# A change to a kernel

A Trainium2 kernel in raw Bass for eight cores. Each change is traced through the code before it is run; then its result is given, and at the end why.

## The inputs

From the reference program:

~~~python
D_MODEL = 1024
BATCH = 8
SEQ = 4096
DEPTH = 1
CHUNK = 64
SUB = 16
N_SUB = CHUNK // SUB
HG_DK = 128
HG_HEADS = D_MODEL // HG_DK
HG_DV = D_MODEL // HG_HEADS
HG_WIDTH = HG_HEADS * HG_DK
HG_VWIDTH = HG_HEADS * HG_DV
CONV_WIDTH = D_MODEL
CONV_TAPS = 31
FFN_HIDDEN = -(-8 * D_MODEL // (3 * 256)) * 256
DEEPNORM_ALPHA = (2 * DEPTH) ** 0.25
DEEPNORM_BETA = (8 * DEPTH) ** -0.25
LN_EPS = 1e-5
IN_WIDTH = 2 * HG_WIDTH + 2 * HG_VWIDTH + 2 * CONV_WIDTH + 2 * D_MODEL
IN_SPLITS = [HG_WIDTH,
             2 * HG_WIDTH,
             2 * HG_WIDTH + HG_VWIDTH,
             2 * HG_WIDTH + 2 * HG_VWIDTH,
             2 * HG_WIDTH + 2 * HG_VWIDTH + CONV_WIDTH,
             2 * HG_WIDTH + 2 * HG_VWIDTH + 2 * CONV_WIDTH,
             2 * HG_WIDTH + 2 * HG_VWIDTH + 2 * CONV_WIDTH + D_MODEL]
kernel_name = "hgrn2_conformer_conv_gated_hybrid"
def setup_inputs(seed: int = 0) -> dict:
    key = jax.random.key(seed)
    ks = jax.random.split(key, 20)
    f32 = jnp.float32
    def nrm(k, shape, scale):
        return jax.random.normal(k, shape, f32) * scale
    return {
        "x": jax.random.normal(ks[0], (BATCH, SEQ, D_MODEL), f32),
        "w_in": nrm(ks[1], (DEPTH, D_MODEL, IN_WIDTH), D_MODEL ** -0.5),
        "lb_param": nrm(ks[2], (DEPTH + 1, HG_WIDTH), 0.1),
        "hg_norm_g": 1.0 + nrm(ks[3], (DEPTH, HG_DV), 0.01),
        "w_hg_out": nrm(ks[4], (DEPTH, HG_VWIDTH, D_MODEL), HG_VWIDTH ** -0.5),
        "conv_w": nrm(ks[5], (DEPTH, CONV_TAPS, CONV_WIDTH), CONV_TAPS ** -0.5),
        "conv_b": nrm(ks[6], (DEPTH, CONV_WIDTH), 0.01),
        "conv_ln_g": 1.0 + nrm(ks[7], (DEPTH, CONV_WIDTH), 0.01),
        "conv_ln_b": nrm(ks[8], (DEPTH, CONV_WIDTH), 0.01),
        "w_conv_out": nrm(ks[9], (DEPTH, CONV_WIDTH, D_MODEL), CONV_WIDTH ** -0.5),
        "w_out": nrm(ks[10], (DEPTH, D_MODEL, D_MODEL), D_MODEL ** -0.5 * DEEPNORM_BETA),
        "ln1_g": 1.0 + nrm(ks[11], (DEPTH, D_MODEL), 0.01),
        "ln1_b": nrm(ks[12], (DEPTH, D_MODEL), 0.01),
        "w_ffn_in": nrm(ks[13], (DEPTH, D_MODEL, 2 * FFN_HIDDEN), D_MODEL ** -0.5),
        "w_ffn_out": nrm(ks[14], (DEPTH, FFN_HIDDEN, D_MODEL), FFN_HIDDEN ** -0.5 * DEEPNORM_BETA),
        "ln2_g": 1.0 + nrm(ks[15], (DEPTH, D_MODEL), 0.01),
        "ln2_b": nrm(ks[16], (DEPTH, D_MODEL), 0.01),
    }
~~~

## The kernel

This version passes the check below.

~~~python
import numpy as np
from contextlib import ExitStack
import concourse.bass as bass
import concourse.mybir as mybir
from concourse.bass_utils import run_bass_kernel_spmd
F32 = mybir.dt.float32
BF16 = mybir.dt.bfloat16
AF = mybir.ActivationFunctionType
ALU = mybir.AluOpType
D = 1024
NH = 8
FFN = 2816
NJJ = FFN // 128
TAPS = 31
IN_W = 8192
ALPHA = 2.0 ** 0.25
LN_EPS = 1e-5
RMS_EPS = LN_EPS * 128.0
N_CORES = 8
SEQ = 4096
TS = 512
NST = SEQ // TS
GRAN = 256
ACT_SETS = {AF.Tanh: "A", AF.Silu: "A", AF.Ln: "B", AF.Exp: "B", AF.Sigmoid: "C"}
XLAT = 0.40
ACT_PEN = 2.6
DMA_RATE = 220000.0
class Prog:
    ENGS = ("pe", "act", "dve", "pool", "sp")
    SAME_SYNC = ("act", "dve", "pool")
    def __init__(self):
        self.ops = []
        self.lastw = {}
        self.readers = {}
        self.dsem_count = {}
        self.dsem_last = {}
        self.epoch = 0
    def add(self, eng, fn, reads=(), writes=(), dsem=None, dur=0.3, lat=0.0, tbl=None, nbytes=0, after=()):
        i = len(self.ops)
        deps = set(after)
        for r in reads:
            w = self.lastw.get(r)
            if w is not None:
                deps.add(w)
        for w_ in writes:
            lw = self.lastw.get(w_)
            if lw is not None:
                deps.add(lw)
            deps.update(self.readers.get(w_, ()))
        for r in reads:
            self.readers.setdefault(r, []).append(i)
        for w_ in writes:
            self.lastw[w_] = i
            self.readers[w_] = []
        deps.discard(i)
        op = dict(eng=eng, fn=fn, deps=deps, dsem=dsem, sig=False, dval=None, ep=self.epoch,
                  dur=dur, lat=lat, tbl=tbl, nbytes=nbytes)
        if dsem is not None:
            if dsem in self.dsem_last:
                deps.add(self.dsem_last[dsem])
            self.dsem_last[dsem] = i
            self.dsem_count[dsem] = self.dsem_count.get(dsem, 0) + 16
            op["dval"] = self.dsem_count[dsem]
        self.ops.append(op)
        return i
    def list_schedule(self):
        ops = self.ops
        n = len(ops)
        body = [i for i in range(n) if ops[i]["fn"] is not None]
        tailops = [i for i in range(n) if ops[i]["fn"] is None]
        succ = [[] for _ in range(n)]
        indeg = [0] * n
        for i in body:
            for d in ops[i]["deps"]:
                succ[d].append(i)
                indeg[i] += 1
        blev = [0.0] * n
        for i in reversed(body):
            m = 0.0
            for j in succ[i]:
                if blev[j] > m:
                    m = blev[j]
            op = ops[i]
            blev[i] = m + op["dur"] + op["lat"] + op["nbytes"] / DMA_RATE
        ready_t = [0.0] * n
        finish = [0.0] * n
        eng_free = {e: 0.0 for e in self.ENGS}
        dma_free = 0.0
        cur_tbl = None
        ready = {e: [] for e in self.ENGS}
        for i in body:
            if indeg[i] == 0:
                ready[ops[i]["eng"]].append(i)
        order = []
        left = len(body)
        while left:
            best = None
            for e in self.ENGS:
                lst = ready[e]
                if not lst:
                    continue
                t_e = max(eng_free[e], min([ready_t[i] for i in lst]))
                if best is None or t_e < best[0]:
                    best = (t_e, e)
            t_e, e = best
            lst = ready[e]
            cands = [i for i in lst if ready_t[i] <= t_e + 1e-9]
            if e == "act":
                i = max(cands, key=lambda q: (blev[q] - (ACT_PEN if (ops[q]["tbl"] not in (None, cur_tbl)) else 0.0), -q))
            else:
                i = max(cands, key=lambda q: (blev[q], -q))
            lst.remove(i)
            op = ops[i]
            dur = op["dur"]
            if e == "act" and op["tbl"] is not None and op["tbl"] != cur_tbl:
                dur += 1.3
                cur_tbl = op["tbl"]
            eng_free[e] = t_e + dur
            if op["dsem"] is not None:
                dma_free = max(dma_free, t_e + dur) + op["nbytes"] / DMA_RATE
                finish[i] = dma_free + op["lat"]
            else:
                finish[i] = t_e + dur + op["lat"]
            order.append(i)
            left -= 1
            for j in succ[i]:
                indeg[j] -= 1
                lat = 0.0 if ops[j]["eng"] == e and op["dsem"] is None else XLAT
                if finish[i] + lat > ready_t[j]:
                    ready_t[j] = finish[i] + lat
                if indeg[j] == 0:
                    ready[ops[j]["eng"]].append(j)
        order += tailops
        remap = {old: new for new, old in enumerate(order)}
        newops = [ops[i] for i in order]
        for op in newops:
            op["deps"] = {remap[d] for d in op["deps"]}
        self.ops = newops
        self.est_makespan = max(finish) if finish else 0.0
    def finalize(self):
        ops = self.ops
        for op in ops:
            keep = set()
            latest = {}
            for d in op["deps"]:
                dop = ops[d]
                if dop["dsem"] is not None:
                    keep.add(d)
                elif dop["eng"] != op["eng"] or op["eng"] in self.SAME_SYNC:
                    if d > latest.get(dop["eng"], -1):
                        latest[dop["eng"]] = d
            for d in latest.values():
                ops[d]["sig"] = True
                keep.add(d)
            op["deps"] = keep
        cnt = {}
        for op in ops:
            if op["dsem"] is None and op["sig"]:
                k = (op["eng"], op["ep"])
                cnt[k] = cnt.get(k, 0) + 1
                op["sval"] = cnt[k]
        self.max_sval = max(cnt.values()) if cnt else 0
        waited = {e: {} for e in self.ENGS}
        for op in ops:
            need = {}
            for d in op["deps"]:
                dop = ops[d]
                if dop["dsem"] is not None:
                    key, val = ("d", dop["dsem"]), dop["dval"]
                else:
                    key, val = ("e", (dop["eng"], dop["ep"])), dop["sval"]
                if val > need.get(key, 0):
                    need[key] = val
            w = waited[op["eng"]]
            waits = []
            for key, val in need.items():
                if val > w.get(key, 0):
                    w[key] = val
                    waits.append((key, val))
            op["waits"] = waits
    def emit(self, block, esems, dsems):
        handles = {"pe": block.tensor, "act": block.scalar, "dve": block.vector,
                   "pool": block.gpsimd, "sp": block.sync}
        for ename in self.ENGS:
            myops = [op for op in self.ops if op["eng"] == ename]
            if not myops:
                continue
            def body(eng, myops=myops, ename=ename):
                for op in myops:
                    for (kind, k), val in op["waits"]:
                        eng.wait_ge(dsems[k] if kind == "d" else esems[k], val)
                    if op["fn"] is None:
                        continue
                    inst = op["fn"](eng)
                    if op["dsem"] is not None:
                        inst.then_inc(dsems[op["dsem"]], 16)
                    elif op["sig"]:
                        inst.then_inc(esems[(ename, op["ep"])], 1)
            handles[ename](body)
class V:
    def __init__(self, ap, k):
        self.ap = ap
        self.k = k
    def r(self, pat, **kw):
        return V(self.ap.rearrange(pat, **kw), self.k)
    def bc(self, axis, shape):
        return V(self.ap.unsqueeze(axis).broadcast_to(shape), self.k)
class Tl:
    def __init__(self, nc, name, base, off, shape, dt):
        assert off % GRAN == 0
        self.esz = 4 if dt == F32 else 2
        n = 1
        for s in shape:
            n *= s
        self.bytes = n * self.esz
        self.off = off
        self.h = nc.alloc_sbuf_tensor_at("sb_" + name, [128] + list(shape), dt, offset=base + off)
        self.idx = np.arange(n).reshape(shape)
        self.cache = {}
    def __getitem__(self, sl):
        if not isinstance(sl, tuple):
            sl = (sl,)
        tag = str(sl)
        if tag not in self.cache:
            e = (self.off + self.idx[sl].ravel() * self.esz) // GRAN
            self.cache[tag] = [("m", int(g)) for g in np.unique(e)]
        return V(self.h[(slice(None),) + sl], self.cache[tag])
    def all(self):
        return self[tuple(slice(None) for _ in self.idx.shape)]
def fsz(ap):
    n = 1
    for d in ap.shape[1:]:
        n *= d
    return n
NPP = 64
NCST = 128 + 4 + TS
def build_nc():
    nc = bass.Bass("TRN2", target_bir_lowering=False)
    def din(name, shape):
        return nc.dram_tensor(name, shape, F32, kind="ExternalInput").ap()
    x_d = din("x", [SEQ, D])
    xt_d = din("xt", [NST, 128, 8 * TS])
    w1_d = din("w1", [NH, 6, 128, 1024])
    tp_d = din("tp", [8, 4, 128, 2048])
    wm_d = din("wm", [8, 128, 4 * 1024])
    wo_d = din("w_out", [D, D])
    f1_d = din("wf1", [NJJ, 128, 2048])
    f2_d = din("w_ffn_out", [FFN, D])
    pp_d = din("pp", [128, NPP])
    lnp_d = din("lnp", [128, 4, D])
    cst_d = din("cst", [128, NCST])
    out_d = nc.dram_tensor("out", [SEQ, D], F32, kind="ExternalOutput").ap()
    yD = nc.dram_tensor("yD", [8, 128, SEQ], F32, kind="Internal").ap()
    onD = nc.dram_tensor("onD", [128, NH, SEQ], BF16, kind="Internal").ap()
    mxD = nc.dram_tensor("mxD", [NST, 128, 8, TS], BF16, kind="Internal").ap()
    f1D = nc.dram_tensor("f1D", [NJJ, 128, 2048], BF16, kind="Internal").ap()
    P = Prog()
    es = ExitStack()
    with es:
        base = (nc.sbuf_base + 255) // 256 * 256
        room = nc.sbuf_usable_end - base
        K = 1024
        def tile(name, off, shape, dt):
            t = Tl(nc, name, base, int(off), shape, dt)
            assert t.off + t.bytes <= room, (name, t.off + t.bytes, room)
            return t
        class Bump:
            def __init__(self, at, end):
                self.at, self.end = int(at), int(end)
            def __call__(self, name, shape, dt):
                t = tile(name, self.at, shape, dt)
                self.at += (t.bytes + GRAN - 1) // GRAN * GRAN
                assert self.at <= self.end, (name, self.at, self.end)
                return t
        top = room // GRAN * GRAN
        c = Bump(0, 7 * K)
        identB = c("identB", [128], BF16)
        ones128 = c("ones128", [128], BF16)
        ones1024 = c("ones1024", [128], BF16)
        cst = c("cst", [NCST], F32)
        pp = c("pp", [NPP], F32)
        lbt = c("lbt", [4, NH], F32)
        st6 = [c(f"st{i}", [12], F32) for i in range(2)]
        mvs = [c(f"mv{i}", [2], F32) for i in range(2)]
        lgs = [c(f"lg{i}", [1], F32) for i in range(2)]
        rss = [c(f"rs{i}", [1], F32) for i in range(2)]
        mask = cst[0:128]
        e_rms = cst[128:129]
        e_ln = cst[129:130]
        e_ln4 = cst[130:131]
        scanmask = cst[132:132 + TS]
        xT = tile("xT", 7 * K, [NST, 8, TS], BF16)
        b = Bump(71 * K, top)
        NW = 10
        Wr = [b(f"W{i}", [8, 128], BF16) for i in range(NW)]
        Tp = [b(f"Tp{i}", [8, 2, 128], BF16) for i in range(4)]
        U2 = b("U2", [32, 129], BF16)
        Y2 = b("Y2", [32, 128], F32)
        YT = [b(f"YT{i}", [1024], F32) for i in range(4)]
        conv_end = b.at
        F = [[b(f"F{i}_{p}", [TS], F32) for i in range(4)] for p in range(2)]
        Qp = [b(f"Qp{p}", [4, 128], BF16) for p in range(2)]
        Qx = [b(f"Qx{p}", [4, 64], BF16) for p in range(2)]
        Kb = [b(f"Kb{p}", [4, 192], BF16) for p in range(2)]
        K2 = [b(f"Kc{p}", [4, 128], BF16) for p in range(2)]
        og = [b(f"og{p}", [TS], BF16) for p in range(2)]
        vt = [b(f"vt{p}", [4, 128], BF16) for p in range(2)]
        Kt = [b(f"Kt{p}", [4, 128], BF16) for p in range(2)]
        Tb = [b(f"Tb{p}", [4, 128], BF16) for p in range(2)]
        Eb = [b(f"Eb{p}", [4], F32) for p in range(2)]
        Am = [b(f"Am{p}", [4, 128], BF16) for p in range(2)]
        osq = [b(f"osq{p}", [TS], BF16) for p in range(2)]
        rso = [b(f"rso{p}", [TS], F32) for p in range(2)]
        onb = [b(f"onb{p}", [TS], BF16) for p in range(4)]
        sgl = [b(f"sgl{p}", [TS], F32) for p in range(2)]
        ub = [b(f"ub{p}", [TS], BF16) for p in range(2)]
        NY = 11
        b2 = Bump(Tp[0].off, conv_end)
        yr = [b2(f"y{i}", [TS], F32) for i in range(NY)]
        cbf = [b2(f"cbf{i}", [TS], BF16) for i in range(2)]
        csq = [b2(f"csq{i}", [TS], BF16) for i in range(2)]
        cmean = b2("cmean", [TS], F32)
        cvar = b2("cvar", [TS], F32)
        cmsq = b2("cmsq", [TS], F32)
        un = [b2(f"un{i}", [8, TS], BF16) for i in range(2)]
        on = b2("on", [8, TS], BF16)
        wj = [tile(f"wj{i}", 71 * K + i * 8 * K, [4, 8, 128], BF16) for i in range(2)]
        b2 = Bump(conv_end, top)
        wj += [b2(f"wj{i}", [4, 8, 128], BF16) for i in range(2, 8)]
        mix = [b2(f"mix{i}", [TS], BF16) for i in range(4)]
        sab = [[b2(f"sab{i}_{q}", [TS], F32) for q in range(2)] for i in range(2)]
        wout = tile("wout", 7 * K, [8, D], BF16)
        wf2 = tile("wf2", 23 * K, [NJJ, D], BF16)
        lnt = tile("lnt", 71 * K, [4, D], F32)
        R = [tile(f"R{i}", Tp[0].off + i * 4 * K, [D], F32) for i in range(4)]
        mxi = [tile(f"mxi{i}", Tp[0].off + 16 * K + i * 8 * K, [8, TS], BF16) for i in range(2)]
        NF = 6
        f1r = [tile(f"f1r{i}", Tp[0].off + 32 * K + i * 4 * K, [2, 8, 128], BF16) for i in range(NF)]
        b3 = Bump(conv_end, top)
        actb = b3("actb", [NJJ, TS], BF16)
        hT = [b3(f"hT{i}", [8, TS], BF16) for i in range(2)]
        R += [b3(f"R{i}", [D], F32) for i in range(4, 8)]
        hb = [b3(f"hb{i}", [D], BF16) for i in range(2)]
        sg3 = [tile(f"sg{i}", 67 * K + i * 2 * K, [TS], F32) for i in range(2)]
        sg3 += [tile(f"sg{i}", 83 * K + i * 2 * K, [TS], F32) for i in range(2, 4)]
        psb = [es.enter_context(nc.psum_tensor(f"psb{i}", [128, 512], F32)) for i in range(8)]
        NEP = 8
        esems = {(e, ep): es.enter_context(nc.semaphore(f"s_{e}_{ep}"))
                 for e in ("pe", "act", "dve", "pool") for ep in range(NEP)}
        block = es.enter_context(nc.Block())
        def ks(*vs):
            out = []
            for v in vs:
                out += v.k
            return out
        def mm(out, lhsT, rhs, start, stop):
            o, l, r = out.ap, lhsT.ap, rhs.ap
            return P.add("pe", lambda e: e.matmul(o, lhsT=l, rhs=r, start=start, stop=stop), ks(lhsT, rhs), out.k,
                         dur=max(60, fsz(r)) / 2400.0 + 0.003, lat=0.15)
        def tr(out, in_):
            o, i, d = out.ap, in_.ap, identB.all().ap
            P.add("pe", lambda e: e.transpose(o, i, d), ks(in_, identB.all()), out.k, dur=0.06, lat=0.15)
        def act(out, in_, func, scale=None, bias=None):
            kw = {}
            rd = list(in_.k)
            ptr = 0
            for nm, v in (("scale", scale), ("bias", bias)):
                if v is None:
                    continue
                if isinstance(v, V):
                    kw[nm] = v.ap
                    rd += v.k
                    ptr += 1
                else:
                    kw[nm] = v
            o, i = out.ap, in_.ap
            return P.add("act", lambda e: e.activation(out=o, in_=i, func=func, **kw), rd, out.k,
                         dur=0.19 + fsz(o) / 1200.0 + 0.09 * ptr, tbl=ACT_SETS.get(func))
        def edur(eng, n, rate):
            return 0.16 + n / 960.0 / rate if eng == "dve" else 0.2 + n * 2.2 / 1200.0
        def tt(out, a, b_, op, eng="dve", rate=1.0):
            o, x, y = out.ap, a.ap, b_.ap
            return P.add(eng, lambda e: e.tensor_tensor(out=o, in0=x, in1=y, op=op), ks(a, b_), out.k,
                         dur=edur(eng, fsz(o), rate))
        def ts(out, a, s1, s2, op0, op1, eng="dve", rate=1.4):
            rd = list(a.k)
            sc = []
            for s in (s1, s2):
                if isinstance(s, V):
                    rd += s.k
                    sc.append(s.ap)
                else:
                    sc.append(s)
            o, x = out.ap, a.ap
            return P.add(eng, lambda e: e.tensor_scalar(out=o, in0=x, scalar1=sc[0], scalar2=sc[1], op0=op0, op1=op1),
                         rd, out.k, dur=(edur(eng, fsz(o), rate) if eng == "dve" else 0.2 + fsz(o) * 1.2 / 1200.0))
        def stt(out, a, s, b_, op0, op1):
            rd = ks(a, b_)
            if isinstance(s, V):
                rd += s.k
                sv = s.ap
            else:
                sv = s
            o, x, y = out.ap, a.ap, b_.ap
            return P.add("dve", lambda e: e.scalar_tensor_tensor(out=o, in0=x, scalar=sv, in1=y, op0=op0, op1=op1),
                         rd, out.k, dur=0.19 + fsz(o) / 960.0)
        def cp(out, in_, eng="dve", rate=1.0):
            if eng == "act":
                return act(out, in_, AF.Copy)
            o, i = out.ap, in_.ap
            return P.add(eng, lambda e: e.tensor_copy(out=o, in_=i), in_.k, out.k,
                         dur=(edur(eng, fsz(o), rate) if eng == "dve" else 0.2 + fsz(o) * 1.2 / 1200.0))
        def memset(out, val, eng="dve"):
            o = out.ap
            return P.add(eng, lambda e: e.memset(o, val), [], out.k, dur=0.1 + fsz(o) / 960.0)
        def vtr(out, in_):
            o, i = out.ap, in_.ap
            return P.add("dve", lambda e: e.transpose(out=o, in_=i), in_.k, out.k, dur=0.16 + fsz(o) / 960.0)
        dnames = []
        def dma(eng, out, in_, reads, writes, dsem, nbytes, after=()):
            if dsem not in dnames:
                dnames.append(dsem)
            return P.add(eng, lambda e: e.dma_start(out=out, in_=in_), reads, writes, dsem=dsem,
                         dur=(0.9 if eng == "pool" else 0.08), lat=2.0, nbytes=nbytes, after=after)
        def load(t, src, dsem, nbytes, cast=False, reads=(), after=()):
            return dma("pool" if cast else "sp", t.ap, src, list(reads), t.k, dsem, nbytes, after)
        ps_free = list(range(8))
        def newps():
            assert ps_free, "out of PSUM banks"
            i = ps_free.pop(0)
            return i
        def relps(*ids):
            for i in ids:
                assert i not in ps_free
                ps_free.append(i)
        def pv(i, a=0, z=512):
            return V(psb[i][:, a:z], [("ps", i)])
        def pv3(i, n):
            return V(psb[i][:].rearrange("p (a b) -> p a b", a=n), [("ps", i)])
        ctr = {}
        def ring(lst, name):
            i = ctr.get(name, 0)
            ctr[name] = i + 1
            return lst[i % len(lst)], i % len(lst)
        load(cst.all(), cst_d, "c0", 128 * NCST * 4)
        load(pp.all(), pp_d, "c1", 128 * NPP * 4)
        def wload(h, q):
            t, i = ring(Wr, "W")
            load(t.all(), w1_d[h, q].rearrange("p (k n) -> p k n", k=8), f"w{i}", 128 * 4096, cast=True)
            return t
        Wh = {}
        def xload(t, pieces):
            n = 8 // pieces
            for i in range(pieces):
                src = xt_d[t].rearrange("p (k n) -> p k n", k=8)[:, i * n:(i + 1) * n, :]
                load(xT[t, i * n:(i + 1) * n, :], src, f"x{t}_{i}", 128 * n * TS * 4, cast=True)
        Wh[("h", 0)] = [wload(0, 0)]
        xload(0, 4)
        Wh[("h", 0)] += [wload(0, q) for q in (1, 2, 3)]
        Wh[("g", 0)] = [wload(0, q) for q in (4, 5)]
        for t in range(1, NST):
            xload(t, 1)
        one = sgl[0]
        memset(one[0:128], 1.0 / 128.0)
        cp(ones128.all(), one[0:128])
        memset(one[128:256], 1.0 / 1024.0)
        cp(ones1024.all(), one[128:256])
        idf = sgl[1]
        memset(idf.all(), 0.0)
        memset(U2[:, 0:1], 0.0)
        memset(Tb[0][0, :], 0.0)
        from_cst = V(cst.h[:, 0:128], cst[0:128].k)
        up = one[256:384]
        cp(up, from_cst)
        tt(idf[1:128], V(cst.h[:, 1:128], mask.k), V(cst.h[:, 0:127], mask.k), ALU.subtract)
        cp(idf[0:1], V(cst.h[:, 0:1], mask.k))
        cp(identB.all(), idf[0:128])
        lb0, lb1 = pp[0:8], pp[8:16]
        gn = pp[16:17]
        tt(lbt[3, :], lb0, lb1, ALU.subtract)
        act(lbt[0, :], lbt[3, :], AF.Sigmoid)
        ts(lbt[1, :], lbt[0, :], -0.5, 0.5, ALU.mult, ALU.add)
        ts(lbt[2, :], lbt[0, :], 0.5, -0.5, ALU.mult, ALU.add)
        ts(lbt[3, :], lbt[0, :], 0.5, 0.5, ALU.mult, ALU.add)
        def cbv(j):
            return pp[24 + j:25 + j]
        def cgv(j):
            return pp[32 + j:33 + j]
        def cbbv(j):
            return pp[40 + j:41 + j]
        last_pe = [0]
        def front(s):
            h, t = divmod(s, 8)
            p = s % 2
            if t == 0 and ("h", h) not in Wh:
                Wh[("h", h)] = [wload(h, q) for q in range(4)]
            wq, wf, wo, wi = Wh[("h", h)]
            F0, F1, F2, F3 = F[p]
            for (w, dst, fn) in ((wf, F1, AF.Tanh), (wq, F0, AF.Silu), (wo, og[p], AF.Silu)):
                ps = newps()
                for kc in range(8):
                    last_pe[0] = mm(pv(ps), w[kc, :], xT[t, kc, :], kc == 0, kc == 7)
                    if kc == 3:
                        yield
                act(dst.all(), pv(ps), fn, scale=(0.5 if fn == AF.Tanh else None))
                relps(ps)
                yield
                if fn == AF.Tanh:
                    act(F2.all(), F1.all(), AF.Ln, scale=lbt[1, h:h + 1], bias=lbt[3, h:h + 1])
                    ts(F3.all(), F1.all(), lbt[2, h:h + 1], lbt[1, h:h + 1], ALU.mult, ALU.add, eng="pool")
                    o, m, i2 = F1.all().ap, scanmask.ap, F2.all().ap
                    P.add("dve", lambda e, o=o, m=m, i2=i2: e.tensor_tensor_scan(
                        out=o, data0=m, data1=i2, initial=0.0, op0=ALU.mult, op1=ALU.add),
                        ks(scanmask, F2.all()), F1.all().k, dur=1.2)
            ps = newps()
            for tl in range(4):
                for kc in range(8):
                    mm(pv(ps, tl * 128, tl * 128 + 128), xT[t, kc, tl * 128:tl * 128 + 128], wi[kc, :],
                       kc == 0, kc == 7)
                if tl % 2 == 1:
                    yield
            cp(vt[p].all(), pv3(ps, 4))
            relps(ps)
            act(F2.all(), F1.all(), AF.Exp)
            yield
            f2v = V(F2.h[:].rearrange("p (b q) -> p b q", b=4), F2.all().k)
            e1 = V(f2v.ap[:, :, 63], F2.all().k)
            e2 = V(f2v.ap[:, :, 127], F2.all().k)
            tt(Qp[p].all(), V(F0.h[:].rearrange("p (b q) -> p b q", b=4), F0.all().k), f2v, ALU.mult)
            tt(Eb[p].all(), e1, e2, ALU.mult, eng="pool")
            tt(Qx[p].all(), Qp[p][:, 64:128], e1.bc(2, [128, 4, 64]), ALU.mult)
            act(F0.all(), F1.all(), AF.Exp, scale=-1.0)
            yield
            kv = Kb[p]
            kout = V(kv.h[:].rearrange("p b (s q) -> p b s q", s=3)[:, :, 0:3:2, :], kv.all().k)
            tt(kout, V(F3.h[:].rearrange("p (b s q) -> p b s q", b=4, s=2), F3.all().k),
               V(F0.h[:].rearrange("p (b s q) -> p b s q", b=4, s=2), F0.all().k), ALU.mult)
            yield
            tt(kv[:, 64:128], kv[:, 0:64], e1.bc(2, [128, 4, 64]), ALU.mult, eng="pool")
            tt(K2[p].all(), kv[:, 64:192], e2.bc(2, [128, 4, 128]), ALU.mult, eng="pool")
            yield
        def back(s):
            h, t = divmod(s, 8)
            p = s % 2
            ps = newps()
            psv = V(psb[ps][:].bitcast(BF16), [("ps", ps)])
            for bb in range(4):
                tr(V(psv.ap[:, bb * 128:bb * 128 + 128], psv.k), K2[p][bb, :])
            cp(Kt[p].all(), V(psv.ap[:, 0:512].rearrange("p (a b) -> p a b", a=4), psv.k), eng="act")
            relps(ps)
            yield
            psA = newps()
            for bb in range(4):
                for hf in range(2):
                    c0 = bb * 128 + hf * 64
                    mm(pv(psA, c0, c0 + 64), Kb[p][bb, hf * 64:hf * 64 + 128], Qp[p][bb, hf * 64:hf * 64 + 64], True, True)
            tt(Am[p].all(), pv3(psA, 4), mask.bc(1, [128, 4, 128]), ALU.mult)
            relps(psA)
            yield
            psK = newps()
            for bb in range(4):
                mm(pv(psK, bb * 128, bb * 128 + 128), Kt[p][bb, :], vt[p][bb, :], True, True)
            yield
            for bb in range(4):
                if bb == 3 and t == 7:
                    if s < 63:
                        memset(Tb[1 - p][0, :], 0.0)
                    continue
                dst = Tb[p][bb + 1, :] if bb < 3 else Tb[1 - p][0, :]
                stt(dst, Tb[p][bb, :], Eb[p][bb:bb + 1], pv(psK, bb * 128, bb * 128 + 128), ALU.mult, ALU.add)
                if bb % 2 == 1:
                    yield
            relps(psK)
            yield
            psO = newps()
            for bb in range(4):
                c0 = bb * 128
                mm(pv(psO, c0, c0 + 128), vt[p][bb, :], Am[p][bb, :], True, False)
                mm(pv(psO, c0, c0 + 64), Tb[p][bb, :], Qp[p][bb, 0:64], False, False)
                mm(pv(psO, c0 + 64, c0 + 128), Tb[p][bb, :], Qx[p][bb, :], False, True)
            act(osq[p].all(), pv(psO), AF.Square)
            yield
            psM = newps()
            mm(pv(psM), ones128.all(), osq[p].all(), True, True)
            act(rso[p].all(), pv(psM), AF.Ln, bias=e_rms)
            relps(psM)
            yield
            act(rso[p].all(), rso[p].all(), AF.Exp, scale=-0.5)
            tt(rso[p].all(), rso[p].all(), og[p].all(), ALU.mult, eng="pool")
            yield
            ob, oi = ring(onb, "onb")
            stt(ob.all(), pv(psO), gn, rso[p].all(), ALU.mult, ALU.mult)
            relps(psO)
            dma("sp", onD[:, h, t * TS:(t + 1) * TS], ob.all().ap, ob.all().k, [("onD", t, h)], f"on{oi}", 128 * TS * 2)
            yield
        tpq = {}
        def glu(k):
            j, t = divmod(k, 8)
            if t == 0 and ("g", j) not in Wh:
                Wh[("g", j)] = [wload(j, 4), wload(j, 5)]
            if t == 5:
                tpq[j] = []
                for q in range(4):
                    tl, i = ring(Tp, "Tp")
                    load(tl.all(), tp_d[j, q].rearrange("p (c s n) -> p c s n", c=8, s=2), f"tp{i}", 128 * 8192, cast=True)
                    tpq[j].append(tl)
            wv, wg = Wh[("g", j)]
            pG, pV = newps(), newps()
            for (ps, w) in ((pG, wg), (pV, wv)):
                for kc in range(8):
                    mm(pv(ps), w[kc, :], xT[t, kc, :], kc == 0, kc == 7)
                    if kc % 4 == 3:
                        yield
            sg, _ = ring(sgl, "sgl")
            act(sg.all(), pv(pG), AF.Tanh, scale=0.5)
            u, _ = ring(ub, "ub")
            stt(u.all(), sg.all(), 1.0, pv(pV), ALU.add, ALU.mult)
            relps(pG, pV)
            yield
            vtr(U2[:, 1 + 16 * t:17 + 16 * t].r("p c q -> p q c"), u.all())
            yield
        def conv(j):
            for c4 in range(8):
                ps = newps()
                tpt = tpq[j][c4 // 2]
                for i in range(4):
                    cc = c4 * 4 + i
                    ci = cc % 8
                    mm(pv(ps, i * 128, i * 128 + 128), tpt[ci, 0, :], U2[cc, 1:129], True, False)
                    mm(pv(ps, i * 128, i * 128 + 128), tpt[ci, 1, :], U2[cc, 0:128], False, True)
                act(Y2[c4 * 4:c4 * 4 + 4, :], pv3(ps, 4), AF.Copy, scale=0.5)
                relps(ps)
                yield
            for q4 in range(4):
                yt, yi = ring(YT, "YT")
                vtr(yt.all(), Y2[:, q4 * 32:q4 * 32 + 32].r("p c q -> p q c"))
                dma("sp", yD[j][:, q4 * 1024:q4 * 1024 + 1024], yt.all().ap, yt.all().k,
                    [("yD", j, 2 * q4), ("yD", j, 2 * q4 + 1)], f"yt{yi}", 128 * 4096)
                yield
        def merged(gens):
            gens = list(gens)
            while gens:
                for g in list(gens):
                    try:
                        next(g)
                    except StopIteration:
                        gens.remove(g)
                        continue
                    yield
        def run(gens):
            for _ in merged(gens):
                pass
        def chain(*gens):
            for g in gens:
                yield from g
        def cast_f1(i, after):
            dma("pool", f1D[i], f1_d[i], [], [("f1D", i)], f"cf{i % 4}", 128 * 12288, after=[after])
        def lnconv(t):
            ys = []
            for j in range(8):
                yt, i = ring(yr, "yr")
                load(yt.all(), yD[j][:, t * TS:(t + 1) * TS], f"y{i}", 128 * TS * 4, reads=[("yD", j, t)])
                ys.append(yt)
            yield
            p1, p2 = newps(), newps()
            for j in range(8):
                cb_, _ = ring(cbf, "cbf")
                cs_, _ = ring(csq, "csq")
                ts(cb_.all(), ys[j].all(), cbv(j), None, ALU.add, ALU.bypass)
                act(cs_.all(), ys[j].all(), AF.Square, bias=cbv(j))
                mm(pv(p1), ones1024.all(), cb_.all(), j == 0, j == 7)
                mm(pv(p2), ones1024.all(), cs_.all(), j == 0, j == 7)
                yield
            cp(cmean.all(), pv(p1), eng="act")
            act(cmsq.all(), pv(p1), AF.Square)
            relps(p1)
            tt(cvar.all(), pv(p2), cmsq.all(), ALU.subtract)
            relps(p2)
            act(cvar.all(), cvar.all(), AF.Ln, bias=e_ln)
            act(cvar.all(), cvar.all(), AF.Exp, scale=-0.5)
            yield
            for j in range(8):
                stt(ys[j].all(), ys[j].all(), cbv(j), cmean.all(), ALU.add, ALU.subtract)
                tt(ys[j].all(), ys[j].all(), cvar.all(), ALU.mult)
                act(un[t % 2][j, :], ys[j].all(), AF.Silu, scale=cgv(j), bias=cbbv(j))
                yield
        def wmload(j):
            load(wj[j].all(), wm_d[j].rearrange("p (s k n) -> p s k n", s=4, k=8), f"wm{j}", 128 * 16384, cast=True)
        def onload(t):
            load(on.all(), onD[:, :, t * TS:(t + 1) * TS], "onl", 128 * 8192, reads=[("onD", t, h) for h in range(8)])
        def merge_tile(t):
            for j in range(8):
                pa, pb, pgb, pga = newps(), newps(), newps(), newps()
                srcs = [(pga, 0, lambda kc: xT[t, kc, :]), (pgb, 1, lambda kc: xT[t, kc, :]),
                        (pb, 2, lambda kc: un[t % 2][kc, :]), (pa, 3, lambda kc: on[kc, :])]
                if j == 7:
                    srcs = [srcs[3], srcs[2], srcs[0], srcs[1]]
                for (ps, si, src) in srcs:
                    for kc in range(8):
                        mm(pv(ps), wj[j][si, kc, :], src(kc), kc == 0, kc == 7)
                    yield
                (sa, sb_), _ = ring(sab, "sab")
                act(sa.all(), pv(pga), AF.Tanh, scale=0.5)
                act(sb_.all(), pv(pgb), AF.Tanh, scale=0.5)
                stt(sb_.all(), sb_.all(), 1.0, pv(pb), ALU.add, ALU.mult)
                stt(sa.all(), sa.all(), 1.0, pv(pa), ALU.add, ALU.mult)
                relps(pga, pgb, pb, pa)
                m, i = ring(mix, "mix")
                tt(m.all(), sa.all(), sb_.all(), ALU.add)
                dma("sp", mxD[t][:, j, :], m.all().ap, m.all().k, [("mxD", t, j)], f"mx{i}", 128 * 1024)
                yield
        P.epoch = 0
        run([front(0)])
        gk = 0
        convs = []
        ncast = 0
        for s in range(64):
            P.epoch = min(3, s // 16)
            gens = [back(s)]
            if s + 1 < 64:
                gens.append(front(s + 1))
            want = min(64, (s + 1) * 64 // 55)
            gg = []
            while gk < want:
                gg.append(glu(gk))
                gk += 1
                if gk % 8 == 0:
                    gg.append(conv(gk // 8 - 1))
            if gg:
                gens.append(chain(*gg))
            if s == 57:
                gens.append(lnconv(0))
            if s >= 8 and s % 2 == 0 and ncast < NJJ:
                cast_f1(ncast, last_pe[0])
                ncast += 1
            run(gens)
            if s == 62:
                wmload(0)
                wmload(1)
        while ncast < NJJ:
            cast_f1(ncast, last_pe[0])
            ncast += 1
        onload(0)
        for j in range(2, 8):
            wmload(j)
        for t in range(NST):
            P.epoch = 4 if t < 4 else 5
            gens = [merge_tile(t)]
            if t + 1 < NST:
                gens.append(lnconv(t + 1))
            if t == 2:
                load(wout.all(), wo_d.rearrange("(k p) n -> p k n", p=128), "wo", 128 * 32768, cast=True)
            if t >= 3:
                a, z = 4 * t - 12, 4 * t - 8
                load(wf2[a:z, :], f2_d[a * 128:z * 128, :].rearrange("(k p) n -> p k n", p=128), f"f2_{t}",
                     128 * 4096 * (z - a), cast=True)
            run(gens)
            if t + 1 < NST:
                onload(t + 1)
        load(lnt.all(), lnp_d, "lnt", 128 * 16384)
        load(wf2[20:22, :], f2_d[20 * 128:22 * 128, :].rearrange("(k p) n -> p k n", p=128), "f2_8", 128 * 8192, cast=True)
        f1q = []
        def f1load(t, jj):
            tl, i = ring(f1r, "f1r")
            load(tl.all(), f1D[jj].rearrange("p (s k n) -> p s k n", s=2, k=8), f"f1_{i}", 128 * 4096, reads=[("f1D", jj)])
            return tl
        def rload(t):
            for tb in range(4):
                i = (t % 2) * 4 + tb
                load(R[i].all(), x_d[t * TS + tb * 128:t * TS + tb * 128 + 128, :], f"r{i}", 128 * 4096)
        def mxload(t):
            load(mxi[t % 2].all(), mxD[t], f"mi{t % 2}", 128 * 8192, reads=[("mxD", t, j) for j in range(8)])
        def lnorm(r, gi, eps, hbt=None):
            q = ctr.get("ln", 0)
            ctr["ln"] = q + 1
            q %= 2
            s6, mv, lg, rs = st6[q], mvs[q], lgs[q], rss[q]
            for hf in range(2):
                o, i = s6[hf * 6:hf * 6 + 6], r[hf * 512:hf * 512 + 512]
                P.add("dve", lambda e, o=o.ap, i=i.ap: e.bn_stats(out=o, in_=i), i.k, o.k, dur=0.68)
            P.add("dve", lambda e, o=mv.all().ap, i=s6.all().ap: e.bn_aggr(out=o, in_=i), s6.all().k, mv.all().k, dur=0.2)
            act(lg.all(), mv[1:2], AF.Ln, bias=eps)
            act(rs.all(), lg.all(), AF.Exp, scale=-0.5)
            yield
            ts(r.all(), r.all(), mv[0:1], rs.all(), ALU.subtract, ALU.mult)
            tt(r.all(), r.all(), lnt[gi, :], ALU.mult)
            tt(r.all(), r.all(), lnt[gi + 1, :], ALU.add)
            if hbt is not None:
                cp(hbt.all(), r.all(), eng="act")
            yield
        def pre(t):
            rload(t)
            mxload(t)
            yield
            for tb in range(4):
                r = R[(t % 2) * 4 + tb]
                for hf in range(2):
                    ps = newps()
                    for kc in range(8):
                        mm(pv(ps), mxi[t % 2][kc, tb * 128:tb * 128 + 128], wout[kc, hf * 512:hf * 512 + 512],
                           kc == 0, kc == 7)
                    rv = r[hf * 512:hf * 512 + 512]
                    stt(rv, rv, 2.0 * ALPHA, pv(ps), ALU.mult, ALU.add)
                    relps(ps)
                    yield
                h_, _ = ring(hb, "hb")
                yield from lnorm(r, 0, e_ln4, h_)
                ps = newps()
                psv = V(psb[ps][:].bitcast(BF16), [("ps", ps)])
                for kc in range(8):
                    tr(V(psv.ap[:, kc * 128:kc * 128 + 128], psv.k), h_[kc * 128:kc * 128 + 128])
                cp(hT[t % 2][:, tb * 128:tb * 128 + 128], V(psv.ap.rearrange("p (a b) -> p a b", a=8), psv.k),
                   eng=("act" if tb % 2 else "dve"))
                relps(ps)
                yield
        def ffn1(t):
            for jj in range(NJJ):
                w = f1load(t, jj)
                pg, pu = newps(), newps()
                for (ps, si) in ((pg, 0), (pu, 1)):
                    for kc in range(8):
                        mm(pv(ps), w[si, kc, :], hT[t % 2][kc, :], kc == 0, kc == 7)
                sg, _ = ring(sg3, "sg3")
                act(sg.all(), pv(pg), AF.Silu)
                tt(actb[jj, :], sg.all(), pv(pu), ALU.mult)
                relps(pg, pu)
                yield
        def ffn2(t):
            for tb in range(4):
                i = (t % 2) * 4 + tb
                r = R[i]
                for hf in range(2):
                    ps = newps()
                    for kc in range(NJJ):
                        mm(pv(ps), actb[kc, tb * 128:tb * 128 + 128], wf2[kc, hf * 512:hf * 512 + 512],
                           kc == 0, kc == NJJ - 1)
                        if kc % 8 == 7:
                            yield
                    rv = r[hf * 512:hf * 512 + 512]
                    stt(rv, rv, ALPHA, pv(ps), ALU.mult, ALU.add)
                    relps(ps)
                    yield
                yield from lnorm(r, 2, e_ln)
                row = t * TS + tb * 128
                dma("sp", out_d[row:row + 128, :], r.all().ap, r.all().k, [], f"o{i}", 128 * 4096)
        P.epoch = 6
        run([pre(0)])
        for t in range(NST):
            P.epoch = 6 if t < 4 else 7
            gens = [chain(ffn1(t), ffn2(t))]
            if t + 1 < NST:
                gens.append(pre(t + 1))
            run(gens)
        dsems = {d: es.enter_context(nc.semaphore("d_" + d)) for d in dnames}
        P.add("sp", None)
        fin = P.ops[-1]
        P.list_schedule()
        P.finalize()
        print("list schedule: estimated makespan %.0f us, %d ops, max count %d, %d dma semaphores" % (
            P.est_makespan, len(P.ops), P.max_sval, len(dnames)))
        fin["waits"] = [(("d", f"o{i}"), P.dsem_count[f"o{i}"]) for i in range(8)]
        P.emit(block, esems, dsems)
    return nc
def make_consts():
    cst = np.zeros((128, NCST), np.float32)
    p = np.arange(128)[:, None]
    t = np.arange(128)[None, :]
    cst[:, 0:128] = (p <= t).astype(np.float32)
    cst[:, 128] = RMS_EPS
    cst[:, 129] = LN_EPS
    cst[:, 130] = 4.0 * LN_EPS
    m = np.ones(TS, np.float32)
    m[::64] = 0.0
    cst[:, 132:132 + TS] = m
    return cst
def pack_params(lb_param, hg_norm_g, conv_b, conv_ln_g, conv_ln_b):
    pp = np.zeros((128, NPP), np.float32)
    pp[:, 0:16] = lb_param.reshape(2, NH, 128).transpose(2, 0, 1).reshape(128, 16)
    pp[:, 16] = hg_norm_g.reshape(128)
    pp[:, 24:32] = conv_b.reshape(8, 128).T
    pp[:, 32:40] = conv_ln_g.reshape(8, 128).T
    pp[:, 40:48] = conv_ln_b.reshape(8, 128).T
    return pp
def toeplitz(conv_w):
    m = np.zeros((1024, 2, 32, 32), np.float32)
    for r in range(32):
        for q in range(32):
            if 0 <= q - r <= 30:
                m[:, 0, r, q] = conv_w[30 - (q - r)]
            if 0 <= q - r + 32 <= 30:
                m[:, 1, r, q] = conv_w[30 - (q - r + 32)]
    m = m.reshape(8, 4, 32, 2, 32, 32)
    out = np.zeros((8, 4, 32, 32, 2, 4, 32), np.float32)
    for g in range(4):
        out[:, g, :, :, :, g, :] = m[:, g].transpose(0, 3, 1, 2, 4)
    out = out.reshape(8, 128, 4, 8 * 2 * 128).transpose(0, 2, 1, 3)
    return np.ascontiguousarray(out)
def blocks(w):
    n = w.shape[1] // 128
    return np.ascontiguousarray(w.reshape(8, 128, n, 128).transpose(2, 1, 0, 3)).reshape(n, 128, 1024)
def make_in_maps(x, w_in, lb_param, hg_norm_g, w_hg_out, conv_w, conv_b, conv_ln_g, conv_ln_b,
                 w_conv_out, w_out, ln1_g, ln1_b, w_ffn_in, w_ffn_out, ln2_g, ln2_b):
    f = lambda a: np.ascontiguousarray(np.asarray(a, dtype=np.float32))
    lnp = np.ascontiguousarray(np.broadcast_to(
        np.stack([f(ln1_g)[0], f(ln1_b)[0], f(ln2_g)[0], f(ln2_b)[0]])[None], (128, 4, D)))
    wb = blocks(f(w_in)[0]).reshape(8, 8, 128, 1024)
    w1 = np.ascontiguousarray(np.stack([wb[0], wb[1], wb[3], wb[2], wb[4], wb[5]], axis=1))
    w1 = w1[:, [0, 1, 2, 3, 4, 5]]
    wm = np.stack([wb[6], wb[7], blocks(f(w_conv_out)[0]), blocks(f(w_hg_out)[0])], axis=2)
    wm = np.ascontiguousarray(wm).reshape(8, 128, 4096)
    fb = blocks(f(w_ffn_in)[0])
    wf1 = np.ascontiguousarray(np.stack([fb[:NJJ], fb[NJJ:]], axis=2)).reshape(NJJ, 128, 2048)
    shared = {
        "w1": w1, "tp": toeplitz(f(conv_w)[0]), "wm": wm, "w_out": f(w_out)[0], "wf1": wf1,
        "w_ffn_out": f(w_ffn_out)[0],
        "pp": pack_params(f(lb_param), f(hg_norm_g)[0], f(conv_b)[0], f(conv_ln_g)[0], f(conv_ln_b)[0]),
        "lnp": lnp, "cst": make_consts(),
    }
    xs = f(x)
    maps = []
    for i in range(xs.shape[0]):
        xt = xs[i].T.reshape(8, 128, NST, TS).transpose(2, 1, 0, 3)
        maps.append(dict(shared, x=xs[i], xt=np.ascontiguousarray(xt).reshape(NST, 128, 8 * TS)))
    return maps
def kernel(**inputs):
    in_maps = make_in_maps(**inputs)
    nc = build_nc()
    res = run_bass_kernel_spmd(nc, in_maps, core_ids=list(range(N_CORES)))
    return np.stack([np.asarray(r["out"], dtype=np.float32) for r in res.results], axis=0)
~~~

## The check

Each version is built for the chip and then run in the instruction-level simulator with its race detector on. The run must end, and the outputs must be finite and agree with the reference within bounds. A version can fail by a data race, a semaphore race, a deadlock, NaN or inf, wrong values, a read of memory that it has not written, or a refusal by the build. The simulator fills memory that was never written with NaN and refuses most reads of bytes that still belong to an earlier tile.

## Change 1, to the kernel above

~~~diff
--- before.py
+++ after.py
@@ -24,6 +24,7 @@
 ACT_SETS = {AF.Tanh: "A", AF.Silu: "A", AF.Ln: "B", AF.Exp: "B", AF.Sigmoid: "C"}
 XLAT = 0.40
 ACT_PEN = 2.6
+ACT_HOLD = 0.0
 DMA_RATE = 220000.0
 class Prog:
     ENGS = ("pe", "act", "dve", "pool", "sp")
@@ -99,13 +100,19 @@
                 lst = ready[e]
                 if not lst:
                     continue
-                t_e = max(eng_free[e], min([ready_t[i] for i in lst]))
+                if e == "act":
+                    t_e = max(eng_free[e], min([ready_t[i] + (
+                        ACT_HOLD if ops[i]["tbl"] not in (None, cur_tbl) else 0.0) for i in lst]))
+                else:
+                    t_e = max(eng_free[e], min([ready_t[i] for i in lst]))
                 if best is None or t_e < best[0]:
                     best = (t_e, e)
             t_e, e = best
             lst = ready[e]
             cands = [i for i in lst if ready_t[i] <= t_e + 1e-9]
             if e == "act":
+                now = [i for i in cands if ops[i]["tbl"] in (None, cur_tbl)]
+                cands = now or cands
                 i = max(cands, key=lambda q: (blev[q] - (ACT_PEN if (ops[q]["tbl"] not in (None, cur_tbl)) else 0.0), -q))
             else:
                 i = max(cands, key=lambda q: (blev[q], -q))
@@ -294,7 +301,7 @@
         NW = 10
         Wr = [b(f"W{i}", [8, 128], BF16) for i in range(NW)]
         Tp = [b(f"Tp{i}", [8, 2, 128], BF16) for i in range(4)]
-        U2 = b("U2", [32, 129], BF16)
+        U2 = b("U2", [129, 32], BF16)
         Y2 = b("Y2", [32, 128], F32)
         YT = [b(f"YT{i}", [1024], F32) for i in range(4)]
         conv_end = b.at
@@ -311,6 +318,7 @@
         Am = [b(f"Am{p}", [4, 128], BF16) for p in range(2)]
         osq = [b(f"osq{p}", [TS], BF16) for p in range(2)]
         rso = [b(f"rso{p}", [TS], F32) for p in range(2)]
+        oo = [b(f"oo{p}", [TS], F32) for p in range(2)]
         onb = [b(f"onb{p}", [TS], BF16) for p in range(4)]
         sgl = [b(f"sgl{p}", [TS], F32) for p in range(2)]
         ub = [b(f"ub{p}", [TS], BF16) for p in range(2)]
@@ -467,7 +475,7 @@
         cp(ones1024.all(), one[128:256])
         idf = sgl[1]
         memset(idf.all(), 0.0)
-        memset(U2[:, 0:1], 0.0)
+        memset(U2[0, :], 0.0)
         memset(Tb[0][0, :], 0.0)
         from_cst = V(cst.h[:, 0:128], cst[0:128].k)
         up = one[256:384]
@@ -506,12 +514,12 @@
                 relps(ps)
                 yield
                 if fn == AF.Tanh:
-                    act(F2.all(), F1.all(), AF.Ln, scale=lbt[1, h:h + 1], bias=lbt[3, h:h + 1])
+                    ts(F2.all(), F1.all(), lbt[1, h:h + 1], lbt[3, h:h + 1], ALU.mult, ALU.add, eng="pool")
                     ts(F3.all(), F1.all(), lbt[2, h:h + 1], lbt[1, h:h + 1], ALU.mult, ALU.add, eng="pool")
                     o, m, i2 = F1.all().ap, scanmask.ap, F2.all().ap
                     P.add("dve", lambda e, o=o, m=m, i2=i2: e.tensor_tensor_scan(
-                        out=o, data0=m, data1=i2, initial=0.0, op0=ALU.mult, op1=ALU.add),
-                        ks(scanmask, F2.all()), F1.all().k, dur=1.2)
+                        out=o, data0=m, data1=i2, initial=1.0, op0=ALU.max, op1=ALU.mult),
+                        ks(scanmask, F2.all()), F1.all().k, dur=1.3)
             ps = newps()
             for tl in range(4):
                 for kc in range(8):
@@ -521,20 +529,20 @@
                     yield
             cp(vt[p].all(), pv3(ps, 4))
             relps(ps)
-            act(F2.all(), F1.all(), AF.Exp)
-            yield
-            f2v = V(F2.h[:].rearrange("p (b q) -> p b q", b=4), F2.all().k)
-            e1 = V(f2v.ap[:, :, 63], F2.all().k)
-            e2 = V(f2v.ap[:, :, 127], F2.all().k)
+            act(F2.all(), F1.all(), AF.Ln)
+            yield
+            f2v = V(F1.h[:].rearrange("p (b q) -> p b q", b=4), F1.all().k)
+            e1 = V(f2v.ap[:, :, 63], F1.all().k)
+            e2 = V(f2v.ap[:, :, 127], F1.all().k)
             tt(Qp[p].all(), V(F0.h[:].rearrange("p (b q) -> p b q", b=4), F0.all().k), f2v, ALU.mult)
             tt(Eb[p].all(), e1, e2, ALU.mult, eng="pool")
             tt(Qx[p].all(), Qp[p][:, 64:128], e1.bc(2, [128, 4, 64]), ALU.mult)
-            act(F0.all(), F1.all(), AF.Exp, scale=-1.0)
+            act(F2.all(), F2.all(), AF.Exp, scale=-1.0)
             yield
             kv = Kb[p]
             kout = V(kv.h[:].rearrange("p b (s q) -> p b s q", s=3)[:, :, 0:3:2, :], kv.all().k)
             tt(kout, V(F3.h[:].rearrange("p (b s q) -> p b s q", b=4, s=2), F3.all().k),
-               V(F0.h[:].rearrange("p (b s q) -> p b s q", b=4, s=2), F0.all().k), ALU.mult)
+               V(F2.h[:].rearrange("p (b s q) -> p b s q", b=4, s=2), F2.all().k), ALU.mult)
             yield
             tt(kv[:, 64:128], kv[:, 0:64], e1.bc(2, [128, 4, 64]), ALU.mult, eng="pool")
             tt(K2[p].all(), kv[:, 64:192], e2.bc(2, [128, 4, 128]), ALU.mult, eng="pool")
@@ -579,6 +587,8 @@
                 mm(pv(psO, c0, c0 + 64), Tb[p][bb, :], Qp[p][bb, 0:64], False, False)
                 mm(pv(psO, c0 + 64, c0 + 128), Tb[p][bb, :], Qx[p][bb, :], False, True)
             act(osq[p].all(), pv(psO), AF.Square)
+            stt(oo[p].all(), pv(psO), gn, og[p].all(), ALU.mult, ALU.mult)
+            relps(psO)
             yield
             psM = newps()
             mm(pv(psM), ones128.all(), osq[p].all(), True, True)
@@ -586,11 +596,9 @@
             relps(psM)
             yield
             act(rso[p].all(), rso[p].all(), AF.Exp, scale=-0.5)
-            tt(rso[p].all(), rso[p].all(), og[p].all(), ALU.mult, eng="pool")
             yield
             ob, oi = ring(onb, "onb")
-            stt(ob.all(), pv(psO), gn, rso[p].all(), ALU.mult, ALU.mult)
-            relps(psO)
+            tt(ob.all(), oo[p].all(), rso[p].all(), ALU.mult, eng="pool")
             dma("sp", onD[:, h, t * TS:(t + 1) * TS], ob.all().ap, ob.all().k, [("onD", t, h)], f"on{oi}", 128 * TS * 2)
             yield
         tpq = {}
@@ -617,7 +625,7 @@
             stt(u.all(), sg.all(), 1.0, pv(pV), ALU.add, ALU.mult)
             relps(pG, pV)
             yield
-            vtr(U2[:, 1 + 16 * t:17 + 16 * t].r("p c q -> p q c"), u.all())
+            vtr(U2[1 + 16 * t:17 + 16 * t, :].r("p q c -> p (q c)"), u.all())
             yield
         def conv(j):
             for c4 in range(8):
@@ -626,8 +634,8 @@
                 for i in range(4):
                     cc = c4 * 4 + i
                     ci = cc % 8
-                    mm(pv(ps, i * 128, i * 128 + 128), tpt[ci, 0, :], U2[cc, 1:129], True, False)
-                    mm(pv(ps, i * 128, i * 128 + 128), tpt[ci, 1, :], U2[cc, 0:128], False, True)
+                    mm(pv(ps, i * 128, i * 128 + 128), tpt[ci, 0, :], U2[1:129, cc], True, False)
+                    mm(pv(ps, i * 128, i * 128 + 128), tpt[ci, 1, :], U2[0:128, cc], False, True)
                 act(Y2[c4 * 4:c4 * 4 + 4, :], pv3(ps, 4), AF.Copy, scale=0.5)
                 relps(ps)
                 yield
@@ -869,8 +877,8 @@
     cst[:, 128] = RMS_EPS
     cst[:, 129] = LN_EPS
     cst[:, 130] = 4.0 * LN_EPS
-    m = np.ones(TS, np.float32)
-    m[::64] = 0.0
+    m = np.zeros(TS, np.float32)
+    m[::64] = 1.0
     cst[:, 132:132 + TS] = m
     return cst
 def pack_params(lb_param, hg_norm_g, conv_b, conv_ln_g, conv_ln_b):
~~~

### Trace

1. The hunks, in order.
- `ACT_HOLD = 0.0`: a new constant.
- `list_schedule`: the ACT ready time adds `ACT_HOLD`, and same-table candidates are preferred. This alters order only.
- `U2` goes from `[32, 129]` to `[129, 32]`; the size stays 8256 bytes.
- New `oo[p]`: two `[512]` F32 tiles, 4096 bytes in bump `b`.
- The `U2` memset now covers `U2[0, :]`.
- `front`: `F2` is written by a pool `ts` instead of `Ln`; the scan becomes max/mult with `initial=1.0`.
- `front`: `F2 = Ln(F1)`; `e1`, `e2`, `f2v` read `F1`; `Exp(-x)` runs in place on `F2`; `kout` reads `F2`.
- `back`: `stt` into `oo[p]` from `psO`; `relps(psO)` moves earlier; `ob` is written on pool.
- `glu` and `conv`: `U2` indices follow the new layout.
- `scanmask` is inverted: 1 at multiples of 64, 0 elsewhere.

2. Scheduler. Can the choice come out empty or break an order? With `ACT_HOLD` 0.0, `t_e` equals the old formula, so `cands` is non-empty, and `now or cands` keeps it so. An op enters `ready` only at `indeg[j] == 0`, so `order` stays topological. Every wait in `finalize` points to an earlier op of one global order, which leaves no cycle. DMA counts are chained by `deps.add(self.dsem_last[dsem])`. Epochs for a same-engine dependency: `latest` keeps the highest index per engine, which covers earlier ones because the Trainium skill, "PSUM — Partial Sum Buffer", states the ScalarE, VectorE and GpSimd queues are strict FIFO and matmuls complete in order.

3. Space in `b`, from 72704, each tile rounded to 256. `Wr` 20480, `Tp` 16384, `U2` 8448, `Y2` 16384, `YT` 16384 give `conv_end` = 150784, unchanged. After it: `F` 16384, `Qp` 2048, `Qx` 1024, `Kb` 3072, `K2`, `og`, `vt`, `Kt`, `Tb` 2048 each (10240), `Eb` 512, `Am` 2048, `osq` 2048, `rso` 4096, `oo` 4096, `onb` 4096, `sgl` 4096, `ub` 2048: 55808, ending at 206592. The passing second bump from `conv_end` holds six `wj` (49152), `mix` 4096 and `sab` 8192, 61440 in all, ending at 212224 within `top`. The new end is 5632 bytes below that. Aliases with later phases share granule keys `("m", g)`, so they are ordered by `add`.

4. The scan arithmetic. The old call was `op0=mult, op1=add` with the mask 0 at chunk starts, and it passed as a segmented cumulative sum; that fixes the form as state = (data0 op0 state) op1 data1. The new form is state = max(mask, state) · f. Here f = `lbt[1]`·tanh + `lbt[3]` = 0.5(1−lb)·tanh + 0.5(1+lb), exactly the old argument of `Ln`, lying in (lb, 1).
- Column 0: max(1, 1.0)·f0 = f0.
- Column 1: max(0, f0)·f1 = f0·f1.
- Column 64: the state is below 1, so max(1, state) = 1 and the result is f64.
- Column 511: the product of f448..f511.

So `F1` holds what the old `Exp(F1)` put in `F2`. Can it underflow and send `Ln` to −inf? lb = sigmoid of a difference with deviation about 0.14, so lb is around 0.4 to 0.6; 0.4^64 is about 3e-26, a normal fp32 value. The typical product is about 0.75^64, near 1e-8. `Exp(-Ln)` gives the reciprocal, the same magnitude as the old `Exp(-F1)`. The scan has two SBUF tensor inputs both starting at partition 0, and `max` and `mult` are plain ALU operations; whether the builder limits the pair of scan operations is not printed, and the Trainium skill does not say. `scanmask` has no other reader.

5. Ordering on `F1` and `F2`. ACT `Tanh` writes `F1`. Both pool `ts` ops read `F1` and pointer scalars `lbt`, all SBUF, written in the prologue. The scan writes `F1.all().k`, so `deps.update(self.readers...)` makes it wait for both pool reads, and it reads `F2` after the pool write. `act(F2, F1, Ln)` waits for the scan both as writer of `F1` and as reader of `F2`. The in-place `Exp` follows on ACT, which is in `SAME_SYNC`, so it gets a semaphore wait. `kout` reads `F3` and `F2` under their keys. `Qp`, `Eb`, `Qx`, `kv[:, 64:128]` and `K2` read `e1`, `e2` with `F1.all().k`; the next `Tanh` into that `F1`, in `front(s + 2)`, waits on these readers. `F0` now only holds silu(q), read by the `Qp` product, whose value is q·cumprod as before.

6. `psO` and `oo`. The ACT `Square` and the new DVE `stt` both read `psO`, in consecutive lines. Is there an order between them? In `add`, a read only does `w = self.lastw.get(r)`; readers are consulted only for writes. Both ops therefore depend on the last matmul into `("ps", psO)` and not on each other. The `stt`'s other keys are `og[p]`, `gn` and the write of `oo[p]`, which depend on `front(s)`'s `Silu`, the `pp` load and the pool `tt` of step s−2; none comes after `Square` of step s. In the old code the DVE read of `psO` also read `rso[p]`, which descends from `osq[p]` through `psM`, `Ln`, `Exp` and the pool `tt`; that chain ordered it after `Square`, and it goes with the removed `stt`. The similar pairs elsewhere do not share this shape: in `lnconv` both reads of `p1` are on ACT, and in `glu`, `merge_tile` and `ffn1` ACT and DVE read different banks.

At s = 0, both wait for the same PE count and start together on all 128 partitions and 512 columns of one bank. The Trainium skill, "PSUM — Partial Sum Buffer", states that a ScalarE read together with a VectorE read of one bank and quadrant raises `PSUM_COLLISION` and returns wrong data. Could an unrelated wait order them by chance? DVE would need an earlier wait on an ACT count at or past `Square`, or on something itself ordered after `Square`, or the reverse. Both become ready at the same modelled time, and the scheduler gains nothing from delaying either; over 64 steps such a chance order cannot be expected every time. The conflict is first possible in `back(0)`.

7. Rest of `back`. The earlier `relps(psO)` is safe: the next matmul into the bank writes the key and waits on both readers. `oo[p]` is written by the `stt` before its only read. `ob = oo · rso` on pool has only SBUF operands; the value is o·gn·og·rstd as before. The `onD` DMA reads `ob`'s keys.

8. `U2`. The old write put transposed element q·32+c at `U2[c, 1+16t+q]`; the new one puts it contiguously at `U2[1+16t+q, c]`. For t = 0 that is rows 1..16, for t = 7 rows 113..128, and row 0 comes from the memset, so all 129 rows are written. `U2[1:129, cc]` is 128 elements with step 32, a byte offset of 2·cc that is element-aligned, and it stays inside the partition's row. The values equal the old `U2[cc, 1:129]`. Keys computed from `idx` span all granules, so `glu(j+1)`'s writes wait for `conv(j)`'s reads.

9. Weighing. Space, scan values, `F1`/`F2` ordering, the `U2` layout and the schedule close in steps 2 to 5, 7 and 8. One fault remains: the ACT and DVE reads of `psO` with no semaphore between them, repeated in all 64 steps. The doubt is whether the race detector counts two reads of one bank; the hardware rule does. A build refusal of the max/mult scan rests on no printed line and ranks lower. The forecast is a PSUM bank conflict, first met in `back(0)`.

Verdict before the run: it fails with a data race (chance of passing: 30 in 100).

### Result

The version failed with a data race.

~~~text
PsumBankConflict: PSUM bank conflict (core 0): DVE READ(psb4) and the earlier Activation READ(psb4) both use PSUM bank 4, partitions 0-31, and nothing orders them: the earlier instruction is Activation instruction #14 and engine DVE is only synchronized with Activation instructions through #11.
Prior Instruction I-16263 : ACT Activation out=[dt.bfloat16@sb_osq0_106_set:[[512, 128], [1, 512]]] in=[dt.float32@psb4_set:[[512, 128], [1, 512]], 0, 1, 0] func=ActivationFunctionType.Square  update:S[s_act_0]++1
Current Instruction I-19277 : DVE TensorScalarPtr out=[dt.float32@sb_oo0_110_set:[[512, 128], [1, 512]]] in=[dt.float32@psb4_set:[[512, 128], [1, 512]], dt.float32@sb_pp_47_set+16:[[64, 128], [1, 1]], dt.bfloat16@sb_og0_94_set:[[512, 128], [1, 512]]] op0=AluOpType.mult reverse0=False op1=AluOpType.mult reverse1=False apply_transpose=False is_tensor_scalar_addr=False is_scalar_tensor_tensor=True is_tensor_tensor_scan=False negate_second_output=False  update:S[s_dve_0]++1
~~~

## Trying a fix

Step 6 found this: the message's Activation #14 is `Square` of `psb4` into `osq0`, and DVE, synchronized only through #11, runs the `stt` into `oo0`. One edge between them repairs it; `osq[p]`'s keys among the `stt`'s reads give it at every step.

~~~diff
--- before.py
+++ after.py
@@ -588,5 +588,5 @@
                 mm(pv(psO, c0 + 64, c0 + 128), Tb[p][bb, :], Qx[p][bb, :], False, True)
             act(osq[p].all(), pv(psO), AF.Square)
-            stt(oo[p].all(), pv(psO), gn, og[p].all(), ALU.mult, ALU.mult)
+            stt(oo[p].all(), pv(psO), V(gn.ap, gn.k + osq[p].all().k), og[p].all(), ALU.mult, ALU.mult)
             relps(psO)
             yield
~~~

`lastw` of `osq[p]` is now `Square`, so `finalize` gives DVE a wait on its count or on a later ACT count. The operands and the space stay the same; the next `Square` into `osq[p]` also waits for this `stt`, which is no cycle. The schedule and the counts shift a little. The failure came in `back(0)`, so a fault in later phases could still be hidden, but steps 3 to 8 leave no other one in view. Chance of passing: 88 in 100.

The patched version passed the check.

The run confirms the order that the patch adds: the check ends clean with the rest of change 1 in place, though the patched version was not run on a chip. The patch cures the fault. It gives up the overlap of the two reads, which the bank forbids, fixes their order as `Square` before the `stt`, and makes a later `Square` into the same `osq[p]` wait for this `stt`. The code shows no other place to mend.

## Why change 1 failed

The Trainium skill, "PSUM — Partial Sum Buffer", gives the deciding rule: two different engines on one bank and quadrant at once collide, a read against a read included. `Prog.add` orders no read after a read, so before the change only the `rso[p]` operand held the DVE read back. A chip would be harmed when the reads overlap: the page reports `PSUM_COLLISION` and wrong data for colliding readers.

The trace in hindsight. Step 6 decided it. One figure in step 8 is off: `U2[1:129, cc]` starts at row 1, so its byte offset in the tile is 64 + 2·cc, and 2·cc is that of `U2[0:128, cc]`; both are element-aligned, so the step's conclusion stands. Step 5 lists `Qp` among the readers of `e1` and `e2`; its product reads `f2v`, which carries the same `F1` keys, so the order drawn there holds. Step 3's sums recount to 150784, 55808, 206592, 212224 and 5632.

The result settles step 9's doubt: the checker counts two reads of one bank as a conflict. It names one pair, so the repetition "in all 64 steps" rests on the code alone. The patched version keeps the max/mult scan, so the builder accepts it and the simulated values agree within the bounds; step 4 had left that acceptance open and inferred the scan's form from the passing code. Step 3 bounded `top` through the passing second bump, since its value is not printed. The buffers with index 0 and the low Activation number make `back(0)` likely.

To carry over. When a change moves or adds a reader of a PSUM bank and quadrant on a second engine, and the dependency tracker orders reads only after writes, check what orders the two readers against each other. Check also whether a removed operand was the chain that ordered them before.
